# A change to a kernel

A Trainium2 kernel in raw Bass. Each change is traced through the code before it is run; then its result is given, and at the end why.

## The inputs

From the reference program:

~~~python
D_MODEL = 1024
BATCH = 1
SEQ = 512
DEPTH = 2
N_MIXERS = 2
N_HYENA = (DEPTH + 1) // 2
N_RWKV = DEPTH // 2
RMS_EPS = 1e-6
HY_ORDER = 2
HY_N_PROJ = HY_ORDER + 1
HY_SHORT_CONV = 3
HY_EMB = 33
HY_BANDS = (HY_EMB - 1) // 2
HY_FILTER_WIDTH = 64
HY_DECAY_TARGET = 1e-2
HY_FAST_DECAY_PCT = 0.3
HY_SLOW_DECAY_PCT = 1.5
RW_HEAD = 64
RW_HEADS = D_MODEL // RW_HEAD
RW_DECAY_LORA = 64
RW_ICLR_LORA = 64
RW_VRES_LORA = 32
RW_GATE_LORA = 128
RW_GN_EPS = RW_HEAD * 1e-5
RW_N_LERP = 6
D_FF = ((8 * D_MODEL // 3 + 255) // 256) * 256
FFN_CONV = 3
_first_inputs = first_inputs
_narrow_inputs = first_inputs
DEPTH_2 = 1
MLA_HEADS = 4
QK_NOPE_DIM = 64
QK_ROPE_DIM = 32
V_HEAD_DIM = 64
Q_RANK = D_MODEL // 4
KV_RANK = D_MODEL // 8
ROPE_BASE = 10000.0
Q_BLOCK = 128
SG_GROUPS = 4
SG_WIDTH = D_MODEL // 4
SG_CHUNK = 128
CONV_WIDTH = D_MODEL // 4
CONV_K = 3
POOL_WINDOWS = (2, 4, 8, 16)
POOL_WIDTH = D_MODEL // 4
POOL_GROUP = POOL_WIDTH // 4
N_BRANCH = 4
EPS = 1e-6
N_MOD = 6
def setup_inputs(seed=0):
    out = dict(first_inputs(seed))
    for name, value in second_inputs(seed + 1).items():
        if name != "x":
            out[name + "_2"] = value
    for name, value in third_inputs(seed + 2).items():
        if name != "x":
            out[name + "_3"] = value
    return out
def setup_inputs(seed=0):
    import zlib
    import numpy as np
    out = dict(_drawn_inputs(seed))
    spreads = {}
    factors = {'gate_b_2': 3.44,
     'b_dw_3': 5.614,
     'g_conv_ln_3': 3.853,
     'b_conv_ln_3': 3.636,
     'g_out_attn_3': 3.644,
     'g_out_conv_3': 3.742,
     'g_norm2_3': 2.696}
    for name, (base, spread) in spreads.items():
        noise = np.random.default_rng([zlib.crc32(name.encode()), seed]).standard_normal(out[name].shape)
        drawn = base * np.exp(spread * noise) if base else spread * noise
        out[name] = jnp.asarray(drawn.astype(out[name].dtype))
    for name, factor in factors.items():
        out[name] = (out[name] * factor).astype(out[name].dtype)
    return out
~~~

## The kernel

This version passes the check below. Parts that the changes do not touch are left out, as marked.

~~~python
from contextlib import ExitStack, nullcontext
import numpy as np
import concourse.bass as bass
from concourse import mybir
F32 = mybir.dt.float32
F32R = mybir.dt.float32r
I32 = mybir.dt.int32
ACT = mybir.ActivationFunctionType
ALU = mybir.AluOpType
AX = mybir.AxisListType
P = 128
S = 512
# ... lines 13 to 19 left out
SLAB = 1024
# ... lines 21 to 25 left out
CH = 64
NCH = S // CH
# ... lines 28 to 38 left out
PARAMS = [
# ... lines 40 to 42 left out
    ("rw_mu", 48), ("rw_w0", 16), ("rw_a0", 8), ("rw_k_k", 8), ("rw_k_a", 8), ("rw_r_k", 8),
# ... lines 44 to 79 left out
        self.name, self.tiles, self.per_tile, self.slabs = name, tiles, per_tile, slabs
# ... lines 81 to 120 left out
        self.st, self.j, self.it, self.body = st, j, it, body
        self.idx = j if it is None else it * body + j
        self.bank = (st.tile0 + j) % BANKS
# ... lines 124 to 145 left out
def build(nc, d, out):
    ctx = ExitStack()
    with ctx:
# ... lines 149 to 175 left out
        arena = sb("arena", [P, NT, S])
# ... lines 177 to 186 left out
        gp = ctx.enter_context(nc.psum_tensor("gp", [P, BANKS, S], F32))
        aux = ctx.enter_context(nc.psum_tensor("aux", [P, BANKS, S], F32))
# ... lines 189 to 209 left out
        def slab_wait(pe, slab, it=None, per_it=0):
# ... lines 211 to 232 left out
        def split_act(act, slab, st, it=None, per_it=0):
# ... lines 234 to 392 left out
        def inverse_root(act, a, scale, eps, bank=0, into=None):
# ... lines 394 to 437 left out
        def norm_act(act, a, n, src, sq, src_wait, scale, eps="eps", root_wait=None, first=None):
            for k in range(n):
                if first and k == DT - 2:
                    split_first_act(act, first)
# ... lines 442 to 468 left out
        def constants_pe(n, bank=None):
# ... lines 470 to 497 left out
        def pre_norm_act(act, a, first=None):
            norm_act(act, a, DT, Xk, Hk, x_wait(act, n_act), 1.0 / D, first=first)
# ... lines 500 to 683 left out
        def hyena_act(act, a):
            nc.scalar.preload_act_table_set("natural_log_exp_and_others")
            act.wait_ge(par_in, 16)
            first = STAGE["hy_in"]
            for k in range(DT):
# ... lines 689 to 691 left out
                if k in (1, DT - 1):
                    split_act(act, first.slab0 + (k > 1), first)
# ... lines 694 to 759 left out
        def hyena_dve(dve, v):
# ... lines 761 to 844 left out
            for t in loop_tiles(dve, STAGE["hy_idft"]):
                consume_wait(dve, t)
                u, skip, ps = arena[:, hU + t.j, :], pcol("hy_skip", t.j), gp[:, t.bank, :]
                first, back = u[:, 0:256], u[:, 511:255:-1]
                v.go(nc.vector.scalar_tensor_tensor(out=first, in0=first, scalar=skip, in1=ps[:, 0:256],
# ... lines 850 to 852 left out
                v.go(nc.vector.tensor_tensor(first, first, ps[:, 256:512], ALU.add))
# ... lines 854 to 880 left out
        ADA_GROUP = 4
        def ada_load(sp, i, it=None, per_it=0):
# ... lines 883 to 886 left out
        def ada_dve(dve, v, i, it=None):
# ... lines 888 to 892 left out
            if i % ADA_GROUP == ADA_GROUP - 1:
                first = i - (ADA_GROUP - 1)
                sums = par[:, POFF["mod_sums3"]:POFF["mod_sums3"] + ADA_GROUP]
                b = par[:, bass.ds(POFF["b_ada3"] + (first if it is None else it * ADA_GROUP + first), ADA_GROUP)]
# ... lines 897 to 954 left out
                dve.wait_ge(gate_act, gated(layer, t, q) + 2)
                p = q if t.it is None else t.it * 4 + q
                nc.vector.tensor_tensor(ffG_low[:, p, :], ffPROD,
                                        ffG_high[:, p, :].bitcast(F32), ALU.subtract).then_inc(pair_done, 1)
            for t in loop_tiles(dve, STAGE[f"up{layer}"], v):
                y, z = arena[:, ffT + t.j % 4, :], gp[:, t.bank, :]
                consume_wait(dve, t)
                v.go(nc.vector.tensor_tensor(z, z, root[:], ALU.mult))
                v.tell(hy_scaled)
                if t.j % 2 == 0 and (t.j or t.it is not None):
                    product_low(t, t.j // 2 - 1)
                dve.wait_ge(aff_ready, at(2 * base + 1, t, 1))
                v(nc.vector.scalar_tensor_tensor(out=y[:, 1:S], in0=z[:, 0:S - 1], scalar=ff_cols(layer, t, 0),
                                                 in1=y[:, 1:S], op0=ALU.mult, op1=ALU.add))
                v.go(nc.vector.scalar_tensor_tensor(out=y[:, 0:S - 1], in0=z[:, 1:S], scalar=ff_cols(layer, t, 2),
                                                    in1=y[:, 0:S - 1], op0=ALU.mult, op1=ALU.add))
                if t.j % 2 == 0:
                    v.tell(drained[t.bank], gate_ready)
                else:
                    v.tell(drained[t.bank])
                    dve.wait_ge(gate_act, gated(layer, t, t.j // 2) + 1)
                    v.go(nc.vector.tensor_tensor(ffPROD, y, ffGATE, ALU.mult))
                    v.tell(gate_ready)
                if layer:
                    ada_up_dve(dve, v, t)
            product_low(Tile(STAGE[f"up{layer}"], 2 * F1T - 1, None, 8), F1T - 1)
            if layer:
                ada_down_dve(dve, v, 0)
            if layer:
                final_gain_dve(dve, v, lambda j: ada_down_dve(dve, v, j + 1) if j < DT - 1 else None)
            else:
                residual_dve(dve, v, f"down{layer}", sq=arena_tiles(ffX2))
        wR, wK, wV, wA, wS, wXX, wLA, wLB = 0, 8, 16, 24, 32, 48, 32, 40
        wTA, wTG = 64, 65
        HOLD = STAGE["rw_g2"].slab0
        rw_xx = sem("rw_mix")
        MIX_W, MIX_A, MIX_G = 1, 4, 5
        MIX = (0, 2, 3)
        MIX_STAGE = ("rw_r", "rw_k", "rw_v")
        MIX_PARTS = (mixB_high, mixB_low), (mixA_high, mixA_low)
        LORA0 = STAGE["rw_lora1"].slab0
        by_k = lambda t: t.rearrange("p (k n) -> p k n", n=P)
        MU_W, MU_G = (by_k(arena[:, lo:lo + 2, :].rearrange("p a b -> p (a b)")) for lo in (56, 58))
        RAW_W, RAW_WX, RAW_A, RAW_G, RAW_GX = (arena[:, i, :] for i in (wV, 62, wTA, wTG, 63))
        AROUND = arena[:, 56, :]
        lora_w, lora_psum, lora_raw, lora_lin = f_arg, f_pre, f_sin, f_dec
        mix_made, mix_high = ut_psum, ut_ready
        F3, F8 = 3, DT
        lora_ready = sem("lora_ready")
        rkv_ready = sem("rkv_ready")
        Hf = H[:, :, :].rearrange("p a b -> p (a b)")
        LO, HI = slice(0, 64), slice(64, 128)
        HEADS = (LO, HI)
        DIRS = range(2)
        TILES = [(j, p, h) for j in range(NCH // 2) for p, h in ((0, 0), (1, 1), (0, 1), (1, 0))]
        wide = lambda t: t.rearrange("p (j h x) -> p j h x", h=2, x=2 * CH)
        narrow = lambda t: t.rearrange("p (j h x) -> p j h x", h=2, x=CH)
        swap = lambda t: t.rearrange("p j q x -> p q j x")
        AR = [ring[:, d_, :].rearrange("p (j k q x) -> p j k q x", k=2, q=2, x=CH) for d_ in range(2)]
        G = [wide(ring[:, 2 + d_, :]) for d_ in range(2)]
        MIXED = scratch[:, :, :].rearrange("p b (j h x) -> p b j h x", h=2, x=2 * CH)
        MB, TB = ([MIXED[:, 2 * d_ + i] for d_ in range(2)] for i in range(2))
        MK = [wide(Hf[:, d_ * SLAB:(d_ + 1) * SLAB]) for d_ in range(2)]
        BETA, KT = ([H[:, 4 + 2 * i + d_, :] for d_ in range(2)] for i in range(2))
        XS, XT, T1 = ([arena[:, 48 + 2 * i + d_, :] for d_ in range(2)] for i in range(3))
        TT, KVQ = XT, T1
        KK, NORMS = arena[:, 54, :], arena[:, 55, 0:DT * 8]
# ... lines 1022 to 1027 stand in the diff
        KCOLS = lambda p: KSIDE(p)[:, 2 * (p // 4):2 * (p // 4) + 2]
        KROWS, KPICK = arena[:, 53, :], ident.rearrange("q (g r) -> q g r", g=4)[:, :, 0:4].rearrange("q g (a i) -> q a g i", a=2)
        W2_ORDER = (0, DT, 1, DT + 1, *range(2, DT), *range(DT + 2, 2 * DT))
        A2_SHARED, W2_SHARED = (2, 4, 6), (4, 5, 6, 7)
        raw_copied = lora_lin
        RAW = F8 + 2 + len(A2_SHARED) + len(W2_SHARED)
        rates_ready = lambda p: 3 * DT + 6 + 3 * max(p - 1, 0)
        EX, T3 = ([arena[:, 60 + 2 * i + d_, :] for d_ in range(2)] for i in range(2))
        RESET = arena[:, wTA, :]
        TBS = scratch[:, 1:4:2, :].rearrange("p b (c x) -> p b c x", x=2 * CH)
        HALF = S // 2
        ch = lambda t: t.rearrange("p (c x) -> p c x", x=CH)
        both64 = lambda t: t.rearrange("p d (c x) -> p d c x", x=CH)
        four = lambda m, w: m.unsqueeze(1).unsqueeze(1).broadcast_to((P, 2, NCH // 2, w))
        over = lambda m, w=CH: m.unsqueeze(1).broadcast_to((P, NCH, w))
        cs = lambda c: slice(c * CH, (c + 1) * CH)
        at4 = lambda j, i: slice((2 * j + i) * CH, (2 * j + i + 1) * CH)
        half4 = lambda i, j: slice(i * HALF + j * CH, i * HALF + (j + 1) * CH)
        LOOPED = LEVELS - 1
        gpf = gp[:, :, :].rearrange("p b x -> p (b x)")
        MIDDLE = [gpf[:, (2 * d_ + 1) * S - HALF:(2 * d_ + 1) * S + HALF] for d_ in DIRS]
        (rw_kkr, rw_ksq, rw_ksum, rw_kroot, rw_rn, rw_vtok, rw_vt, rw_cum, rw_exp, rw_alpha, rw_beta, rw_kn,
         rw_Mb, rw_Mk, rw_mb, rw_mk, rw_tok, rw_tokst, rw_w0, rw_w0st, rw_lower, rw_T1, rw_T1st, rw_dX, rw_XS,
         rw_dXT, rw_XT, rw_AU, rw_AUst, rw_RT, rw_rt, rw_Q, rw_kvq, rw_Sp, rw_S, rw_in, rw_Y, rw_yst, rw_bon, rw_bsum,
         rw_mean, rw_yc, rw_sq2, rw_var, rw_root2, rw_gn, rw_zero) = (
            sem("rw_" + x) for x in
            ("kkr ksq ksum kroot rn vtok vt cum exp alpha beta kn Mb Mk mb mk tok tokst w0 w0st lower T1 T1st dX XS dXT "
             "XT AU AUst RT rt Q kvq Sp S in Y yst bon bsum mean yc sq2 var root2 gn zero").split())
        YSQ, CENTRE = (lambda p: H[:, p, :]), arena[:, 55, 2 * P:3 * P]
        rw_scaled, rw_freed = rw_kroot, rw_rn
        VALUE_ROOTS = DT + 1
        def n2(it, d):
            return it * 2 + d + 1
        def n_tok(it, i):
            return it * 3 + i + 1
        def n_lv(it, lv, d):
            return it * (2 * LOOPED) + 2 * lv + d + 1
        def n_xs(it, lv, d):
            return it * (2 * LEVELS) + 2 * lv + d + 1
        def n_step(it, j, d):
            return it * (2 * (NCH - 2)) + 2 * (j - 1) + d + 1
        yg_ready = sem("yg_ready")
        rw_gated, rw_high = rw_zero, rw_kkr
        order = lambda d: range(NCH) if d == 0 else range(NCH - 1, -1, -1)
        def heads_mm(out, lhsT, rhs, start=True):
            for h in HEADS:
                last = nc.tensor.matmul(out[h], lhsT[h], rhs[h], start=start, stop=True, skip_group_check=True)
            return last
        def quarter_mm(out, lhsT, rhs, rows, cols, start=True):
            return nc.tensor.matmul(out[HEADS[cols]], lhsT[HEADS[rows]], rhs[HEADS[rows]], start=start, stop=True,
                                    skip_group_check=True)
        side_of = lambda d, p: p if d == 0 else 1 - p
        def rwkv_pe(pe):
            st = STAGE["rw_lora1"]
            tiles = list(loop_tiles(pe, st))
            side = [by_k(ring[:, (LORA0 + s) % RING, :]) for s in range(3)]
            for n, (w, out, slabs) in enumerate(((side[0], tiles[0], 0), (MU_W, tiles[1], 1), (side[1], tiles[2], 1),
                                                 (side[2], tiles[3], 0), (MU_G, None, 1))):
                if out:
                    bank_wait(pe, out)
                pe.wait_ge(lora_w, F3 + n + 1)
                dst = gp[:, out.bank, :] if out else aux[:, 1, :]
                for k in range(DT):
                    if n == 0 and k == 2:
                        folded_norm_pe(pe, arena_tiles(ffX2))
                    if n == 0:
                        pe.wait_ge(x_ready, DT + k + 1)
                    last = nc.tensor.matmul(dst, w[:, k, :], X[:, k, :], start=(k == 0), stop=(k == DT - 1))
                last.then_inc(lora_psum, 1)
                if slabs:
                    pe.wait_ge(lora_psum, F3 + n + 1)
                    pe.sem_inc(slab_done, slabs)
            n_pe.h += DT
            def key_norms(j):
                if j == DT - 2:
                    for p in range(DT):
                        pe.wait_ge(rw_ksq, p + 1)
                        g = p % 4
                        last = nc.tensor.matmul(aux[32 * g:32 * g + 32, 1, :], KSIDE(p), KSQ(p), start=(p < 4), stop=(p >= 4),
                                                skip_group_check=True)
                    last.then_inc(lora_psum, 1)
                if j == DT - 1:
                    pe.wait_ge(lora_raw, F3 + 6)
                    for b in range(S // P):
                        out = aux[:, 2, 0:DT * 8].rearrange("q (a g b i) -> q b a g i", a=2, g=4, b=4)[:, b]
                        last = nc.tensor.matmul(out, KROWS[:, b * P:(b + 1) * P], KPICK, start=True, stop=True)
                    last.then_inc(rw_ksum, 1)
            def key_roots(p, banks, bank):
                for b in range(S // P):
                    for i, h in enumerate(HEADS):
                        r = NORMS[:, p * 8 + 2 * b + i:p * 8 + 2 * b + i + 1].broadcast_to((P, HD))
                        last = nc.tensor.matmul(banks[h, bank, b * P:(b + 1) * P], r, ident, start=True, stop=True)
                last.then_inc(rw_ksum, 1)
            def values(p, bank):
                for j in range(NCH // 2):
                    last = nc.tensor.transpose(bank[:, j * P:(j + 1) * P], arena[:, wV + p, j * P:(j + 1) * P], ident)
                last.then_inc(rw_vtok, 1)
            for m in range(3):
                split_pe(pe, MIX_STAGE[m], *(tiles_of(x) for x in MIX_PARTS[m % 2]),
                         before=lambda k, m=m: pe.wait_ge(rw_xx, m * DT + k + 1), beside=key_norms if m == 2 else None)
            pe.wait_ge(rw_rn, 1)
            key_roots(0, aux, 0)
            pe.wait_ge(lora_ready, 3)
            for name in ("rw_a2", "rw_w2"):
                st = STAGE[name]
                slab_wait(pe, st.slab0)
                slot = st.slab0 % RING
                for t in loop_tiles(pe, st):
                    bank_wait(pe, t)
                    col = t.j if name == "rw_a2" else W2_ORDER[t.j]
                    half = slice(0, P) if name == "rw_a2" else LO if col < DT else HI
                    src = arena[:, wTA, :] if name == "rw_a2" else root[half, :]
                    i = col % DT
                    last = nc.tensor.matmul(gp[:, t.bank, :], ring[half, slot, i * P:(i + 1) * P], src,
                                            start=True, stop=True)
                    if t.j == st.tiles - 1:
                        last.then_inc(slab_done, 1)
                    shared_tile_done(t, last)
            t0 = STAGE["rw_g2"].tile0
            for b in range(BANKS):
                pe.wait_ge(drained[b], (t0 - b + BANKS - 1) // BANKS)
            def first_products(it, d):
                pe.wait_ge(rw_alpha, n2(it, d))
                pe.wait_ge(rw_beta, n2(it, d))
                for j, p, h in TILES:
                    last = quarter_mm(gp[:, 2 * d + h, j * P:(j + 1) * P], BETA[d][:, at4(j, side_of(d, p))], AR[d][:, j, :, p, :], h,
                                      side_of(d, p))
                last.then_inc(rw_Mb, 1)
# ... lines 1156 to 1162 stand in the diff
                    for j in range(NCH // 2):
                        last = nc.tensor.transpose(aux[:, bank + d, j * P:(j + 1) * P], src(d, j), ident)
                last.then_inc(rw_tok, 1)
            def lower_products(it):
                for d in DIRS:
                    pe.wait_ge(rw_beta, n2(it, d))
                    for j, p, h in TILES:
                        out = aux[HEADS[side_of(d, p)], 2 + h, d * HALF + j * CH:d * HALF + (j + 1) * CH]
                        last = nc.tensor.matmul(out, AR[d][HEADS[h], j, 0, p, :], BETA[d][HEADS[h], at4(j, side_of(d, p))],
                                                start=True, stop=True, skip_group_check=True)
                last.then_inc(rw_lower, 1)
            def opening(it):
                for d in DIRS:
                    pe.wait_ge(rw_XS, n_xs(it, 0, d))
                tokens(2, lambda d, j: BETA[d][:, j * P:(j + 1) * P])
                if it:
                    pe.wait_ge(rw_yst, it)
                else:
                    pe.wait_ge(rw_vt, 1)
                    pe.wait_ge(rw_kkr, 2)
                tokens(0, lambda d, j: ring[:, d, 2 * j * P:(2 * j + 1) * P])
            def inverse(it):
                for d in DIRS:
                    pe.wait_ge(rw_mb, n2(it, d))
                with pe.Fori(0, LOOPED) as lv:
                    summed = [lv * 2 + n_xs(it, 0, d) for d in DIRS]
                    def transposed(d):
                        for j in range(NCH // 2):
                            for p in range(2):
                                rows = HEADS[side_of(d, p)]
                                last = nc.tensor.transpose(aux[:, 2 * (1 - d) + p, cs(j)], XS[d][rows, j * P:(j + 1) * P],
                                                           const("eye64")[rows, :])
                        last.then_inc(rw_dXT, 1)
                    def first(d):
                        for j, p, h in TILES:
                            last = quarter_mm(MIDDLE[d][:, half4(p, j)], MB[d][:, j, h, 0:64], XS[d][:, at4(j, h)],
                                              side_of(d, p), h)
                        last.then_inc(rw_T1, 1)
                    pe.compute_val(summed[0])
                    pe.wait_ge(rw_mb, n2(it, 0))
                    pe.wait_ge(rw_XS, summed[0])
                    first(0)
                    pe.wait_ge(rw_tokst, n_tok(it, 0))
                    transposed(0)
                    pe.compute_val(summed[1])
                    pe.wait_ge(rw_tokst, n_tok(it, 1))
                    pe.wait_ge(rw_XS, summed[1])
                    transposed(1)
                    first(1)
                    for d in DIRS:
                        level = lv * 2 + n_lv(it, 0, d)
                        pe.compute_val(level)
                        pe.wait_ge(rw_mb, n2(it, d))
                        pe.wait_ge(rw_T1st, level)
                        pe.wait_ge(rw_XT, level)
                        for j, p, h in TILES:
                            last = quarter_mm(MIDDLE[d][:, half4(h, j)], XT[d][:, half4(p, j)], T1[d][:, half4(p, j)], h,
                                              side_of(d, p))
                        last.then_inc(rw_dX, 1)
            def carry(it, more):
                def spread():
                    for d in DIRS:
                        pe.wait_ge(rw_XS, n_xs(it, LOOPED, d))
                    for j, p, h in TILES:
                        for d in DIRS:
                            out = gp[:, 2 * d + j // 2, ((j % 2) * 2 + h) * P:((j % 2) * 2 + h + 1) * P]
# ... lines 1229 to 1240 stand in the diff
                pe.wait_ge(rw_tokst, n_tok(it, 2))
                key_products(it, 1)
                for d in DIRS:
                    pe.wait_ge(rw_AUst, n2(it, d))
                    pe.wait_ge(rw_mk, n2(it, d))
# ... lines 1246 to 1253 stand in the diff
                        out = gp[:, 2 * (1 - d) + p, cs(j)]
# ... lines 1255 to 1281 stand in the diff
                        key_roots(it + 2, gp, 3)
                if more:
                    first_products(it + 1, 0)
                    for d in DIRS:
                        pe.wait_ge(rw_S, n_step(it, NCH - 2, d))
                    lower_products(it + 1)
                    pe.wait_ge(rw_vt, it + 2)
                    if it < DT - 2:
                        pe.wait_ge(rw_kkr, it + 3)
                    first_products(it + 1, 1)
                pe.wait_ge(rw_in, it + 1)
                for j in range(1, NCH):
                    for d in DIRS:
                        if j == NCH - 1:
                            pe.wait_ge(rw_S, n_step(it, j - 1, d))
                        c = order(d)[j]
                        last = heads_mm(aux[:, c % 2, cs(c // 2)], state(j, d), RB[d][:, cs(c)], start=False)
                last.then_inc(rw_Y, 1)
            for d in DIRS:
                first_products(0, d)
            pe.wait_ge(rw_kkr, 1)
            pe.wait_ge(rw_kroot, 1)
            lower_products(0)
            values(0, aux[:, 0, :])
            key_roots(1, aux, 1)
            for it in range(DT):
                opening(it)
                inverse(it)
                carry(it, it < DT - 1)
            pe.wait_ge(rw_yst, DT)
            def centre(p):
                if p > 1:
                    pe.wait_ge(rw_yc, p - 1)
                nc.tensor.matmul(aux[:, p % 2, :], CENTRE, arena[:, wS + p, :], start=True, stop=True).then_inc(rw_mean, 1)
            def bonus(p):
                pe.wait_ge(rw_bon, p + 1)
                if p > 1:
                    pe.wait_ge(rw_gn, p - 1)
                nc.tensor.matmul(gp[:, p % 2, :], bones, arena[:, wK + p, :], start=True, stop=True).then_inc(rw_bsum, 1)
            def squares(p):
                pe.wait_ge(rw_yc, p + 1)
                for b in range(S // P):
                    last = nc.tensor.matmul(aux[:, 2 + p // 4, p * 8 + 2 * b:p * 8 + 2 * b + 2], YSQ(p)[:, b * P:(b + 1) * P],
                                            bones[:, 0:P:HD], start=True, stop=True)
                if p % 4 == 3:
                    last.then_inc(rw_var, 1)
            def scales(p):
                pe.wait_ge(rw_sq2, p // 4 + 1)
                if p % 4 > 1:
                    pe.wait_ge(rw_freed, p)
                elif p > 3:
                    pe.wait_ge(rw_yc, DT)
                key_roots(p, gp if p < 4 else aux, (2 if p < 4 else 0) + p % 2)
            for p in range(DT):
                centre(p)
                bonus(p)
                if p:
                    squares(p - 1)
                if p == 5:
                    constants_pe(1, gp[:, 3, :])
                    scales(0)
                    scales(1)
                if p > 5:
                    scales(p - 4)
            squares(DT - 1)
            st = STAGE["rw_g2"]
            slab_wait(pe, st.slab0)
# ... lines 1349 to 1361 left out
        def rwkv_act(act, a):
# ... lines 1363 to 1366 left out
                out = (RAW_W, RAW_WX, RAW_A, RAW_G, RAW_GX)[n]
                a.go(nc.scalar.activation(out, gp[:, tiles[n].bank, :] if n < 4 else aux[:, 1, :], ACT.Copy))
                a.tell(*([drained[tiles[n].bank]] if n < 4 else []), lora_raw)
            def high(i):
                act.wait_ge(mix_made, F8 + i + 1)
                nc.scalar.activation(mixB_high[:, i, :], arena[:, wLB + i, :], ACT.Copy).then_inc(mix_high, 1)
            split_first_act(act, "rw_r", 0, 1)
            high(0)
            raw(0)
            high(1)
            raw(1)
            high(2)
            split_first_act(act, "rw_r", 1, 2)
            high(3)
            raw(2)
            high(4)
            high(5)
            split_first_act(act, "rw_r", 2, 3)
            raw(3)
            high(6)
            high(7)
            raw(4)
            copy_act(act, a, "rw_r", arena_tiles(wR), done=rkv_ready)
            act.wait_ge(lora_lin, F8 + 2)
            for dst, src, func in ((root[:], RAW_W, ACT.Tanh), (RAW_G, RAW_G, ACT.Sigmoid)):
                nc.scalar.activation(dst, src, func).then_inc(lora_ready, 1)
            copy_act(act, a, "rw_k", arena_tiles(wK), done=rkv_ready)
            for t in loop_tiles(act, STAGE["rw_v"], a):
                split_ahead_act(act, t)
                if t.j == DT - 2:
                    act.wait_ge(rw_xx, 3 * DT)
                    act.wait_ge(lora_psum, F3 + 6)
                    nc.scalar.activation(KROWS, aux[:, 1, :], ACT.Copy).then_inc(lora_raw, 1)
                if t.j == DT - 1:
                    act.wait_ge(rw_ksum, 1)
                    nc.scalar.activation(NORMS, aux[:, 2, 0:DT * 8], ACT.Sqrt).then_inc(rw_kroot, 1)
                    nc.scalar.preload_act_table_set("sigmoid_and_others")
                consume_wait(act, t)
                a.go(nc.scalar.activation(arena[:, wV + t.j, :], gp[:, t.bank, :], ACT.Copy))
                a.tell(drained[t.bank], rkv_ready)
            for t in loop_tiles(act, STAGE["rw_a2"], a):
                if t.j in A2_SHARED:
                    continue
                consume_wait(act, t)
                if t.j < 2:
                    a.go(nc.scalar.activation(arena[:, wA + t.j, :], gp[:, t.bank, :], ACT.Sigmoid, bias=pcol("rw_a0", t.j)))
                    a.tell(drained[t.bank], rkv_ready)
                else:
                    a.go(nc.scalar.activation(arena[:, wA + t.j, :], gp[:, t.bank, :], ACT.Copy))
                    a.tell(drained[t.bank])
            def decays(nxt, d):
                act.wait_ge(rw_cum, n2(nxt, d))
                if nxt:
                    act.wait_ge(rw_beta, n2(nxt - 1, d))
                a(nc.scalar.activation(T3[d], EX[d], ACT.Exp, scale=KAPPA))
                nc.scalar.activation(EX[d], EX[d], ACT.Exp, scale=-KAPPA).then_inc(rw_exp, 1)
            def tokens(it, i, bank, dst, scale=1.0):
                act.wait_ge(rw_tok, n_tok(it, i))
                nc.scalar.activation(dst, both64(aux[:, bank:bank + 2, :]), ACT.Copy, scale=scale).then_inc(rw_tokst, 1)
            def unit(it):
                for d in DIRS:
                    nc.scalar.activation(ch(XS[d]), over(const("eye64")), ACT.Copy, scale=-1.0)
            def pair(it, more):
                tokens(it, 0, 2, TBS[:, :, :, 64:128])
                tokens(it, 1, 0, both64(arena[:, 58:60, :]), -1.0)
                for lv in range(LOOPED):
                    for d in DIRS:
# ... lines 1434 to 1439 stand in the diff
                for d in DIRS:
                    act.wait_ge(rw_AU, n2(it, d))
                    nc.scalar.activation(ring[:, 2 + d, :].rearrange("p (b x) -> p b x", x=S), gp[:, 2 * d:2 * d + 2, :],
                                         ACT.Copy, scale=-1.0).then_inc(rw_AUst, 1)
                if more:
                    decays(it + 1, 1)
                for d in DIRS:
                    act.wait_ge(rw_w0, n2(it, d))
                    nc.scalar.activation(W0[d], gp[:, d, :], ACT.Copy).then_inc(rw_w0st, 1)
                if more:
                    unit(it + 1)
                    if it < DT - 2:
                        rates(it + 2)
                    value_tokens(it + 1, gp[:, 2, :])
                act.wait_ge(rw_Y, it + 1)
                nc.scalar.activation(swap(narrow(arena[:, wS + it, :])), aux[:, 0:2, 0:HALF].rearrange("p q (j x) -> p q j x", x=CH),
                                     ACT.Copy).then_inc(rw_yst, 1)
            def value_tokens(p, bank):
                act.wait_ge(rw_vtok, p + 1)
                nc.scalar.activation(arena[:, 56, :], bank, ACT.Copy).then_inc(rw_vt, 1)
            def rates(p):
                if p == 2:
                    act.wait_ge(raw_copied, RAW)
                for x, bias in ((arena[:, wA + p, :], pcol("rw_a0", p)), (arena[:, wS + p, :], pcol("rw_w0", p)),
                                (arena[:, wS + DT + p, :], pcol("rw_w0", DT + p))):
                    nc.scalar.activation(x, x, ACT.Sigmoid, bias=bias).then_inc(rkv_ready, 1)
                nc.scalar.preload_act_table_set("exp_and_others")
            for t in loop_tiles(act, STAGE["rw_w2"], a):
                i = W2_ORDER[t.j]
                if t.j in W2_SHARED:
                    continue
                consume_wait(act, t)
                if t.j < 4:
                    a.go(nc.scalar.activation(arena[:, wS + i, :], gp[:, t.bank, :], ACT.Sigmoid, bias=pcol("rw_w0", i)))
                    a.tell(drained[t.bank], rkv_ready)
                else:
                    a.go(nc.scalar.activation(arena[:, wS + i, :], gp[:, t.bank, :], ACT.Copy))
                    a.tell(drained[t.bank])
                if t.j == 3:
                    for d in DIRS:
                        decays(0, d)
            unit(0)
            value_tokens(0, aux[:, 0, :])
            for it in range(DT):
                pair(it, it < DT - 1)
            def deviations(i):
                act.wait_ge(rw_var, i + 1)
                nc.scalar.activation(NORMS[:, 32 * i:32 * i + 32], aux[:, 2 + i, 32 * i:32 * i + 32], ACT.Sqrt,
                                     scale=1.0 / HD, bias=const("gn_eps")).then_inc(rw_root2, 1)
            for p in range(DT):
                act.wait_ge(rw_mean, p + 1)
                nc.scalar.activation(YSQ(p), aux[:, p % 2, :], ACT.Square)
                nc.scalar.activation(arena[:, wS + p, :], aux[:, p % 2, :], ACT.Copy).then_inc(rw_yc, 1)
                if p == 4:
                    deviations(0)
                if p == 5:
                    split_first_act(act, "rw_o")
            deviations(1)
            for t in loop_tiles(act, STAGE["rw_g2"]):
                act.wait_ge(rw_gated, 1 + t.j + 1)
                nc.scalar.activation(hyH_high[:, t.j, :], gp[:, t.bank, :], ACT.Copy).then_inc(rw_high, 1)
            residual_gain_act(act, a, "rw_o", "norm_ffn", DT, tiles_of(ffH), arena_tiles(ffSQ[1]))
        def rwkv_pool(pool, g):
            cols = lambda name, at_, n: par[:, POFF[name] + at_:POFF[name] + at_ + DT].unsqueeze(2).broadcast_to((P, DT, n))
            gain = lambda n: cols("norm_mix", DT, n)
            mu = lambda m, n: cols("rw_mu", m * DT, n)
            slabs = [by_k(ring[:, (LORA0 + s) % RING, :]) for s in range(3)]
# ... lines 1507 to 1530 left out
            for nxt in range(1, DT):
                it = nxt - 1
                k, aa, tmp = arena[:, wK + nxt, :], arena[:, wA + nxt, :], arena[:, wS + DT + it, :]
# ... lines 1534 to 1539 left out
                if it == 0:
                    pool.wait_ge(rw_alpha, n2(0, 1))
                    pool.wait_ge(rw_beta, n2(0, 1))
                bonus(it)
                kk = narrow(KK)
                pool.wait_ge(rw_tok, n_tok(it, 0))
                for d in DIRS:
                    e, seen, edge = narrow(EX[d]), slice(1 - d, CH - d), slice((CH - 1) * d, (CH - 1) * d + 1)
                    pool.wait_ge(rw_exp, n2(nxt, d))
                    for q in range(2):
                        g.go(nc.gpsimd.tensor_tensor(narrow(BETA[d])[:, :, side_of(d, q), :], narrow(aa)[:, :, q, :],
                                                     narrow(T3[d])[:, :, q, :], ALU.mult))
                    pool.wait_ge(rw_Mk, n2(it, d))
# ... lines 1553 to 1556 left out
                pool.wait_ge(rw_rt, n2(it, 1))
                for d in DIRS:
                    g.go(nc.gpsimd.tensor_tensor(AR[d][:, :, 1], narrow(arena[:, wR + nxt, :]), narrow(EX[d]), ALU.mult))
# ... lines 1560 to 1562 left out
        def rwkv_dve(dve, v):
# ... lines 1564 to 1613 left out
            def decays(nxt, d):
                s, way = arena[:, wS + DT * d + nxt, :], (1, -1)[d]
                if nxt:
                    dve.wait_ge(rkv_ready, rates_ready(nxt))
                    dve.wait_ge(rw_alpha, n2(nxt - 1, d))
                    dve.wait_ge(rw_beta, n2(nxt - 1, d))
                nc.vector.tensor_tensor_scan(EX[d][:, ::way], RESET, s[:, ::way], 0.0, ALU.mult, ALU.add).then_inc(rw_cum, 1)
            def side(t, lv, d):
                return t.rearrange("p (t a c b) -> p t a c b", t=NCH, c=2, b=1 << lv)[:, :, :, d, :]
            def merging(lv, d):
                m = const("level", lv * 64, lv * 64 + 64).rearrange("p (a c b) -> p a c b", c=2, b=1 << lv)[:, :, d, :]
                return m.unsqueeze(1).broadcast_to((P, NCH, CH >> (lv + 1), 1 << lv))
            def pairs(it, d):
# ... lines 1627 to 1630 left out
                nc.vector.copy_predicated(XS[d].rearrange("p (j q a c) -> p q j a c", q=2, a=CH // 2, c=2)[:, :, :, :, d],
                                          m.unsqueeze(1).unsqueeze(1).broadcast_to((P, 2, NCH // 2, CH // 2)),
                                          odd(aux[:, 2:4, d * HALF:(d + 1) * HALF])).then_inc(rw_XS, 1)
            def level(it, lv):
                for d in DIRS:
# ... lines 1636 to 1638 left out
            def add(it, lv):
                for d in DIRS:
                    dve.wait_ge(rw_dX, n_lv(it, lv - 1, d))
                    x = XS[d].rearrange("p (j h a c b) -> p h j a c b", h=2, j=NCH // 2, c=2, b=1 << lv)[:, :, :, :, d, :]
                    m = MIDDLE[d].rearrange("p (h j a c b) -> p h j a c b", h=2, j=NCH // 2, c=2, b=1 << lv)[:, :, :, :, d, :]
# ... lines 1644 to 1674 left out
            raw_copies("rw_a2", A2_SHARED, lambda j: wA + j)
            dve.wait_ge(rw_kkr, 1)
            dve.wait_ge(rkv_ready, 3 * DT + 1)
            k, aa = arena[:, wK, :], arena[:, wA, :]
# ... lines 1679 to 1683 left out
            for d in DIRS:
# ... lines 1685 to 1688 left out
            kk = narrow(KK)
            for d in DIRS:
                e, seen, edge = narrow(EX[d]), slice(1 - d, CH - d), slice((CH - 1) * d, (CH - 1) * d + 1)
                dve.wait_ge(rw_exp, n2(0, d))
                for q in range(2):
                    v.go(nc.vector.tensor_tensor(narrow(BETA[d])[:, :, side_of(d, q), :], narrow(aa)[:, :, q, :],
                                                 narrow(T3[d])[:, :, q, :], ALU.mult))
# ... lines 1696 to 1698 left out
                v.go(nc.vector.tensor_tensor(AR[d][:, :, 1], narrow(arena[:, wR, :]), e, ALU.mult))
                v.tell(rw_beta, rw_alpha)
            def pair(it, more):
                dve.wait_ge(rw_Mb, n2(it, 0))
                masked(MB[0], gp[:, 0:2, :], 0).then_inc(rw_mb, 1)
                for d in DIRS:
                    pairs(it, d)
                dve.wait_ge(rw_Mb, n2(it, 1))
# ... lines 1707 to 1709 left out
                for lv in range(1, LEVELS):
                    level(it, lv)
                    if lv < 3:
                        d = lv - 1
                        if it:
                            dve.wait_ge(rw_S, n_step(it - 1, NCH - 2, d))
# ... lines 1716 to 1719 left out
                for d in DIRS:
                    if more:
                        decays(it + 1, d)
                    dve.wait_ge(rw_Mk, n2(it, d))
                    masked(MK[d], aux[:, 2 * (1 - d):2 * (1 - d) + 2, :], d).then_inc(rw_mk, 1)
                for d in DIRS:
                    rt = aux[:, 2 * (1 - d):2 * (1 - d) + 2, :].rearrange("p q (j x) -> p q j x", x=2 * CH)
                    dve.wait_ge(rw_RT, n2(it, d))
                    v.go(nc.vector.tensor_tensor(swap(narrow(TT[d])), rt[:, :, :, 64:128], eyes, ALU.add))
                    v.go(nc.vector.tensor_tensor(swap(narrow(RB[d])), rt[:, :, :, 0:64], swap(AR[d][:, :, 1]), ALU.add))
                    v.tell(rw_rt)
                for d in DIRS:
                    dve.wait_ge(rw_Q, n2(it, d))
                    pc = swap(PC[d].rearrange("p (j q) -> p j q", q=2).unsqueeze(3).broadcast_to((P, NCH // 2, 2, CH)))
                    nc.vector.tensor_tensor(swap(narrow(KVQ[d])), both64(gp[:, 2 * (1 - d):2 * (1 - d) + 2, 0:HALF]), pc,
                                            ALU.mult).then_inc(rw_kvq, 1)
                for d in DIRS:
                    dve.wait_ge(rw_kvq, n2(it, d))
                for j in range(1, NCH - 1):
                    for d in DIRS:
                        c = order(d)[j]
                        q = KVQ[d][:, cs(c)]
# ... lines 1742 to 1744 left out
                if it < DT - 2:
                    dve.wait_ge(rw_beta, n2(it + 1, 1))
# ... lines 1747 to 2005 left out
        def ffn2_pe(pe, b, beside=None):
            before = h_parts_before(pe)
            for i, half_ in enumerate("ab"):
# ... lines 2009 to 2013 left out
                first = F2T * (b - 2) + F2H * i + 2
                split_pe(pe, f"ff2{half_}_{b}", tiles_of(f_high), tiles_of(f_low), ksizes=[DT] * 2,
                         before=lambda k: pe.wait_ge(f_ready, first + k + 1))
# ... lines 2017 to 2055 left out
        pool_high, mla_high, out_high, weighed = rw_mb, rw_mk, rw_kvq, rw_RT
# ... lines 2057 to 2218 left out
        def post_norm_dve(dve, v, gain, after=None):
# ... lines 2220 to 2288 left out
        def two_act(act, a):
# ... lines 2290 to 2314 left out
            def gates(name, first, free):
                for t in loop_tiles(act, STAGE[name], a, body=16):
# ... lines 2317 to 2320 left out
                    a.go(nc.scalar.activation(arena[:, bG + t.j, :], gp[:, t.bank, :], ACT.Sigmoid,
                                              bias=pcol("gate_b2", first + t.j)))
# ... lines 2323 to 3221 left out
        def load_slabs(sp, lo, hi, beside=None, every=1):
# ... lines 3223 to 3228 left out
            first = lo
            full = (hi - first) // RING
            groups = w[first:first + full * RING].rearrange("(n s) p c -> n s p c", s=RING)
            with sp.Fori(0, full) as it:
                for j in range(RING):
                    slot = (first + j) % RING
                    sp.wait_ge(slab_done, it * RING + (first + j - RING + 1))
# ... lines 3236 to 3238 left out
            for g in range(first + full * RING, hi):
# ... lines 3240 to 3476 left out
    two = lambda g: vec(np.concatenate([g[0], g[0]]))
# ... lines 3478 to 3497 left out
        np.triu(np.ones((P, P), np.float32))], axis=1))
# ... lines 3499 to 3535 left out
~~~

## The check

Each version is built for the chip and then run in the instruction-level simulator with its race detector on. The run must end, and the outputs must be finite and agree with the reference within bounds. A version can fail by a data race, a semaphore race, a deadlock, NaN or inf, wrong values, a read of memory that it has not written, or a refusal by the build. The simulator fills memory that was never written with NaN and refuses most reads of bytes that still belong to an earlier tile.

## Change 1, to the kernel above

~~~diff
--- before.py
+++ after.py
@@ -1022,6 +1022,8 @@
         KEEP = arena[:, 55, DT * 8:DT * 9]
         PC = [arena[:, 55, P + d_ * NCH:P + (d_ + 1) * NCH] for d_ in range(2)]
         VT, W0 = narrow(arena[:, 56, :]), [arena[:, 57, :], root[:, :]]
+        CROSSED = lambda p: arena[:, wA + p, :]
+        values_of = lambda p, d: narrow(CROSSED(p)) if d else VT
         AL = [arena[:, 58 + d_, :] for d_ in range(2)]
         RB = AL
         KSQ, KSIDE = (lambda p: arena[:, 56 + p, :]), (lambda p: H[:, 0, 32 * p:32 * p + 32])
@@ -1156,7 +1158,7 @@
             def key_products(it, d):
                 for j, p, h in TILES:
                     last = quarter_mm(aux[:, 2 * (1 - d) + h, j * P:(j + 1) * P], KT[d][:, at4(j, p)], AR[d][:, j, :, p, :],
-                                      h, p)
+                                      h, side_of(d, p))
                 last.then_inc(rw_Mk, 1)
             def tokens(bank, src):
                 for d in DIRS:
@@ -1229,12 +1231,15 @@
                             last = quarter_mm(out, XS[d][:, at4(j, h)], MIXED[:, 2 * d:2 * d + 2, j, h, 64:128],
                                               side_of(d, p), p)
                     last.then_inc(rw_AU, 2)
-                def writes(d):
-                    pe.wait_ge(rw_mk, n2(it, d))
+                def writes():
                     pe.wait_ge(rw_vt, it + 1)
+                    for d in DIRS:
+                        pe.wait_ge(rw_mk, n2(it, d))
                     for j, p, h in TILES:
-                        last = quarter_mm(gp[:, d, at4(j, h)], MK[d][:, j, h, 0:64], VT[:, j, h, :], p, p)
-                    last.then_inc(rw_w0, 1)
+                        for d in DIRS:
+                            last = quarter_mm(gp[:, d, at4(j, h)], MK[d][:, j, h, 0:64], values_of(it, d)[:, j, h, :],
+                                              side_of(d, p), p)
+                    last.then_inc(rw_w0, 2)
                 tokens(0, lambda d, j: KT[d][:, j * P:(j + 1) * P])
                 key_products(it, 0)
                 spread()
@@ -1246,8 +1251,8 @@
                     for j, p, h in TILES:
                         last = quarter_mm(aux[:, 2 * (1 - d) + p, j * P:(j + 1) * P], AL[d][:, at4(j, h)], G[d][:, j, h, :], p, h)
                     last.then_inc(rw_RT, 1)
-                for d in DIRS:
-                    writes(d)
+                    if d == 0:
+                        writes()
                 for d in DIRS:
                     pe.wait_ge(rw_w0st, n2(it, d))
                     for j, p, h in TILES:
@@ -1255,27 +1260,31 @@
                         quarter_mm(out, G[d][:, j, h, 64:128], W0[d][:, at4(j, h)], p, h)
                         last = quarter_mm(out, TB[d][:, j, h, 0:64], VT[:, j, h, :], p, h, start=False)
                     last.then_inc(rw_Q, 1)
-                def inner(j):
-                    for d in DIRS:
-                        for j_, p, h in TILES:
-                            if j_ == j:
-                                out = aux[:, p, cs(j)]
-                                quarter_mm(out, W0[d][:, at4(j, h)], G[d][:, j, h, 0:64], p, h, start=(j == 0 and d == 0))
-                                last = quarter_mm(out, VT[:, j, h, :], MK[d][:, j, h, 64:128], p, h, start=False)
-                    return last
+                def written(j, d, p, h, start=False):
+                    return quarter_mm(aux[:, p, cs(j)], values_of(it, d)[:, j, h, :], MK[d][:, j, h, 64:128], side_of(d, p), h,
+                                      start=start)
+                def inner(first):
+                    for j, p, h in TILES[8 * first:8 * first + 8]:
+                        written(j, 0, p, h, start=(j == 0))
+                        for d in DIRS:
+                            quarter_mm(aux[:, p, cs(j)], W0[d][:, at4(j, h)], G[d][:, j, h, 0:64], p, h, start=False)
+                def inner_crossed():
+                    for j, p, h in TILES:
+                        last = written(j, 1, p, h)
+                    last.then_inc(rw_in, 1)
                 state = lambda j, d: KVQ[d][:, cs(order(d)[j - 1])]
                 pe.wait_ge(rw_rt, n2(it, 1))
                 for j in range(1, NCH - 1):
-                    if j <= NCH // 2:
-                        last = inner(j - 1)
-                        if j == NCH // 2:
-                            last.then_inc(rw_in, 1)
+                    if j < 3:
+                        inner(j - 1)
                     for d in DIRS:
                         if j == 1:
                             pe.wait_ge(rw_kvq, n2(it, d))
                         else:
                             pe.wait_ge(rw_S, n_step(it, j - 1, d))
                         heads_mm(aux[:, 2 + d, 0:64], TT[d][:, cs(order(d)[j])], state(j, d)).then_inc(rw_Sp, 1)
+                    if j == 3:
+                        inner_crossed()
                     if more and j == NCH - 3:
                         values(it + 1, gp[:, 2, :])
                     if it < DT - 2 and j == NCH - 2:
@@ -1434,6 +1443,8 @@
                         act.wait_ge(rw_dXT, n_lv(it, lv, d))
                         nc.scalar.activation(XT[d].rearrange("p (q x) -> p q x", q=2),
                                              aux[:, 2 * (1 - d):2 * (1 - d) + 2, 0:HALF], ACT.Copy).then_inc(rw_XT, 1)
+                for p in range(2):
+                    nc.scalar.activation(CROSSED(it)[HEADS[p]], arena[HEADS[1 - p], 56, :], ACT.Copy)
                 tokens(it, 2, 0, TBS[:, :, :, 0:64])
                 if more:
                     decays(it + 1, 0)
~~~

### Trace

1. Hunks in order.
 - Names: `CROSSED(p)` = `arena[:, wA + p, :]` (columns 24..31); `values_of(p, d)` picks `VT` (arena 56) for d=0 and `CROSSED` for d=1.
 - `key_products`: output half becomes `side_of(d, p)`, aux banks 2(1-d)+h.
 - `writes`: both directions in one pass, gp banks 0 and 1, rows `side_of(d, p)`, `rw_w0` raised by 2 once.
 - RT loop: `writes()` moves between RT(0) and RT(1).
 - `inner`: split into `inner(0)`, `inner(1)` at j=1, 2 and `inner_crossed` at j=3; aux banks 0 and 1, `rw_in`.
 - ACT: two half-swapping copies of arena 56 into `CROSSED(it)`, before `tokens(it, 2, ...)`.

2. Layout of the crossed MK. `quarter_mm` writes `out[HEADS[cols]]` and reads rows `HEADS[rows]`. For d=1, chunk p of pair j now lands in half 1-p, so `MK[1][HEADS[1-p], j, h]` holds chunk p. Both readers use rows `side_of(d, p)`, which is 1-p for d=1. The values need the same placement: `CROSSED(it)[HEADS[p]]` receives `arena[HEADS[1 - p], 56, :]`, so chunk p sits in half 1-p. Contraction rows match for both directions; for d=0 nothing changes.

3. Does the mask still fit a crossed tile? `masked` itself is left out. The call `masked(MK[d], ..., d)` keeps its arguments, and causality inside a chunk depends on the position within 64 tokens, not on the half. `first_products` already places MB for d=1 by `side_of(d, p)`. The printed lines show no reason for the halves to differ.

4. Who else holds arena 24+it? Printed readers of `wA + it` are the setup for tile 0, ACT's own `rates` (from tile 2 on, two pairs earlier) and Pool's `aa` for nxt, whose BETA products are made during the previous pair. ACT writes `CROSSED(it)` after its last `rw_dXT` wait. PE increments `rw_dXT` only after `rw_mb` for the direction, which follows `rw_Mb`, which follows `rw_beta`. The BETA reads are therefore finished. `rates(it + 2)` touches column 24+it+2, a different tile. Later layers' use of these columns is left out; no printed line reads the rates after their own pair.

5. Are the copies' source bytes ready? Arena 56 is written by `value_tokens`, which raises `rw_vt`. PE waits `rw_vt` ≥ 1 in `opening(0)` before its second `tokens`, and ≥ it+2 in the preceding carry for later tiles. ACT then waits on `rw_tok` for i=0 and 1. Thus ACT's read-after-write is carried through PE's semaphore, not merely by queue position.

6. Is `CROSSED` visible to PE? The copies carry no increment, but the following `tokens(it, 2, ...)` raises `rw_tokst` to 3it+3. ACT is strict FIFO in the Trainium skill's TensorE page, and PE executes `pe.wait_ge(rw_tokst, n_tok(it, 2))` before the RT loop and hence before `writes()`. YSQ in this code uses the same form, an unsignalled activation followed by a signalled one. The chain holds for it=0 (value 3) and it=7 (value 24).

7. Legality of the copies: SBUF to SBUF on ACT, 64 partitions, starts 0 and 64, one input, 512 elements, immediate scale. Partitions come from dim 0. The input and output start in different quadrants, which the skill's two-input rule for VectorE does not address, and ACT has only one tensor input. Copy is in every table set, so no table switch arises.

8. `writes()` moved earlier: are gp banks 0 and 1 free? `spread` fills gp 0..3; ACT evacuates `gp[:, 2 * d:2 * d + 2, :]`. At d=0 PE has waited `rw_AUst` ≥ 2it+1, meaning banks 0 and 1 are read. ACT may still be reading banks 2 and 3; `writes()` touches only bank d, so 0 and 1. Q(0) writes banks 2 and 3 after the loop's second `rw_AUst` wait. No bank is shared.

9. Deadlock question: `writes()` now waits `rw_mk` ≥ 2it+2 before RT(1). DVE makes both masks in one loop before waiting on `rw_RT`, and `key_products(it, 1)` was issued before the RT loop. DVE's `decays` waits concern rates, alpha and beta of other stages. ACT waits `rw_w0` ≥ 2it+1 and 2it+2; a single +2 meets both, in the manner of `rw_AU`. No cycle appears.

10. Row tiles in one bank and quadrant, which the skill's PSUM page says collide when TensorE writes come from different row tiles. In `writes`, bank 0 half p gets row half p only; bank 1 half p gets row half 1-p only. Each is consistent, even though d is interleaved. In `key_products`, the bank is picked by h and rows are h. Also consistent. Q(1) enters bank 1 with other rows, but after `rw_w0st`.

11. `inner` against `inner_crossed`: `inner` writes aux bank p from row half p, the crossed part from 1-p, same half h. Is there a fence? `inner(1)` runs at j=2, before the `rw_Sp` matmuls of j=2. At j=3 PE waits `n_step(it, 2, d)` for both directions. DVE makes that state from the j=2 products (its wait lies in left-out lines, but the value needs them), and matmuls complete in order. `inner(1)` has therefore finished before `inner_crossed`. The final Y products use row half h, after `pe.wait_ge(rw_in, it + 1)`, incremented by the last crossed product.

12. Accumulation bits: `TILES` has 16 entries, so slices 0..7 and 8..15 are j=0,1 and j=2,3. For j=0 each (p, h) starts once, clearing bank p in half h; later j find clear bits and overwrite. The W0 terms and crossed terms add with `start=False`. Terms counted: per (j, p, h), two W0, one VT, one CROSSED, matching the former four.

13. Lifetime: `VT` is last read at Q and j=2; ACT overwrites it after `rw_vtok` ≥ it+2, sent at j=5. `CROSSED(it)` is a fresh column each tile. MK is rewritten only after the next `rw_Mk`.

14. Weighing: no fault follows from the printed lines. The riskiest access is the row-tile change into aux banks 0 and 1 by `inner_crossed`, closed by `pe.wait_ge(rw_S, n_step(it, j - 1, d))` at j=3. The remaining doubt is hidden use of arena 24..31 and the hidden mask. The forecast is a pass.

Verdict before the run: it passes the check (chance of passing: 86 in 100).

### Result

The version passed the check. It also gave the right result on a Trainium2 chip.

## Why change 1 passed

A near version failed with a data race:

~~~text
PsumBankConflict: PSUM bank conflict (core 0): PE WRITE(aux) and the earlier PE WRITE(aux) both use PSUM bank 4, partitions 0-31, and nothing orders them: the earlier instruction is PE instruction #3901 and engine PE is only synchronized with PE instructions through #3828. PSUM collision: two Tensor Engine matmuls from different row tiles (stationary operands at SBUF partitions 0 and 64, tiling mode 64x64) write the same PSUM bank quadrant (partitions 0-63 and 0-63) without ordering. The PE array runs different row tiles of one tiling mode concurrently; on trn2 this is NRT error 1004 (PSUM_COLLISION) at 4 or more fp32 columns per matmul and silently wrong sums at 1-2 columns.
[cut]
~~~

From that version to this one:

~~~diff
--- before.py
+++ after.py
@@ -1261,20 +1261,21 @@
                         last = quarter_mm(out, TB[d][:, j, h, 0:64], VT[:, j, h, :], p, h, start=False)
                     last.then_inc(rw_Q, 1)
-                def inner(j):
-                    for d in DIRS:
-                        for j_, p, h in TILES:
-                            if j_ == j:
-                                out = aux[:, p, cs(j)]
-                                quarter_mm(out, W0[d][:, at4(j, h)], G[d][:, j, h, 0:64], p, h, start=(j == 0 and d == 0))
-                                last = quarter_mm(out, values_of(it, d)[:, j, h, :], MK[d][:, j, h, 64:128], side_of(d, p), h,
-                                                  start=False)
-                    return last
+                def written(j, d, p, h, start=False):
+                    return quarter_mm(aux[:, p, cs(j)], values_of(it, d)[:, j, h, :], MK[d][:, j, h, 64:128], side_of(d, p), h,
+                                      start=start)
+                def inner(first):
+                    for j, p, h in TILES[8 * first:8 * first + 8]:
+                        written(j, 0, p, h, start=(j == 0))
+                        for d in DIRS:
+                            quarter_mm(aux[:, p, cs(j)], W0[d][:, at4(j, h)], G[d][:, j, h, 0:64], p, h, start=False)
+                def inner_crossed():
+                    for j, p, h in TILES:
+                        last = written(j, 1, p, h)
+                    last.then_inc(rw_in, 1)
                 state = lambda j, d: KVQ[d][:, cs(order(d)[j - 1])]
                 pe.wait_ge(rw_rt, n2(it, 1))
                 for j in range(1, NCH - 1):
-                    if j <= NCH // 2:
-                        last = inner(j - 1)
-                        if j == NCH // 2:
-                            last.then_inc(rw_in, 1)
+                    if j < 3:
+                        inner(j - 1)
                     for d in DIRS:
                         if j == 1:
@@ -1283,4 +1284,6 @@
                             pe.wait_ge(rw_S, n_step(it, j - 1, d))
                         heads_mm(aux[:, 2 + d, 0:64], TT[d][:, cs(order(d)[j])], state(j, d)).then_inc(rw_Sp, 1)
+                    if j == 3:
+                        inner_crossed()
                     if more and j == NCH - 3:
                         values(it + 1, gp[:, 2, :])
~~~

The easiest place to break was the split of `inner`. Half `h` of aux bank `p` collects products whose stationary rows are half `p` (W0 and `VT`), while the crossed values use `side_of(d, p)`, which is `1-p` for d=1. The PSUM page of the Trainium skill says different row tiles may not access one bank at the same time and software must order them. The message applies that rule to one bank quadrant.

In the near version `inner(j)` issued, for d=1, a W0 product from rows `p` directly followed by a `values_of(it, d)` product from rows `side_of(d, p)`, both into `aux[:, p, cs(j)]`. Its message names stationary partitions 0 and 64 and bank 4, likely aux bank 0. The pair is likely such a W0 and crossed product; the message prints only #3901 and the synchronization limit #3828.

Here all row-`p` products finish issuing at j=2, before that trip's `rw_Sp` matmuls. `if j == 3: inner_crossed()` comes after `pe.wait_ge(rw_S, n_step(it, j - 1, d))` for both directions. That state depends on the j=2 products, so a semaphore chain separates the row tiles. The final products, from rows `h`, follow `pe.wait_ge(rw_in, it + 1)`.

The trace in hindsight. Step 11 decided the case: it found the change of row half in aux banks 0 and 1 and the round trip at j=3, which is what the near version lacked. Its recount holds: `inner(0)` at j=1, `inner(1)` at j=2, crossed products at j=3 behind `n_step(it, 2, d)`. Steps 6, 9 and 12 also recount correctly: `rw_tokst` 3 and 24, one `rw_w0` increment of 2, four products per (j, p, h).

Step 3 rested on the left-out `masked`, step 4 on left-out users of arena 24 to 31, and step 11 on the left-out DVE wait. The simulator pass settles these doubts for the checked run; the separate chip run gave the right result too.

To carry over. When a change swaps the contraction half of some matmuls accumulating into a PSUM bank, list the row half of every product per bank quadrant, and find, between products from different row halves, a semaphore wait on PE that depends on the earlier products having finished, or an explicit drain.
